# A change to a kernel

A Trainium2 kernel in Tile for eight cores. Each change is traced through the code before it is run; then its result is given, and at the end why.

## The inputs

From the reference program:

~~~python
D_MODEL = 1024
BATCH = 1
SEQ = 1024
DEPTH = 1
N_MLSTM_HEADS = 4
MLSTM_WIDTH = D_MODEL // 2
V_HEAD_DIM = MLSTM_WIDTH // N_MLSTM_HEADS
QK_HEAD_DIM = V_HEAD_DIM // 2
QK_WIDTH = N_MLSTM_HEADS * QK_HEAD_DIM
N_GATES = 4 * N_MLSTM_HEADS
CHUNK = 128
N_FOURIER_GROUPS = 4
FOURIER_WIDTH = D_MODEL - MLSTM_WIDTH
FOURIER_GROUP_DIM = FOURIER_WIDTH // N_FOURIER_GROUPS
MIX_WIDTH = MLSTM_WIDTH + FOURIER_WIDTH
IN_SPLITS = [QK_WIDTH, QK_WIDTH, MLSTM_WIDTH, MLSTM_WIDTH, FOURIER_WIDTH, N_GATES]
IN_COLS = sum(IN_SPLITS)
D_FF = 4 * D_MODEL
N_MOD = 6
ALPHA = (2 * DEPTH) ** 0.25
BETA = (8 * DEPTH) ** -0.25
LN_EPS = 1e-5
kernel_name = "hybrid_mlstm_fnet_deepnorm_adaln_block"
_first_inputs = setup_float32
_narrow_inputs = setup_float32
~~~

The reference program's inputs, by name, type and shape, before any split over the cores:

~~~text
x: bfloat16 [1, 1024, 1024]
c: bfloat16 [1, 1024]
w_ada: bfloat16 [1, 1024, 6144]
b_ada: bfloat16 [1, 6144]
w_in: bfloat16 [1, 1024, 2064]
b_gate: bfloat16 [1, 16]
mlstm_norm_w: bfloat16 [1, 512]
w_out: bfloat16 [1, 1024, 1024]
ln1_g: bfloat16 [1, 1024]
ln1_b: bfloat16 [1, 1024]
w_ff1: bfloat16 [1, 1024, 4096]
b_ff1: bfloat16 [1, 4096]
w_ff2: bfloat16 [1, 4096, 1024]
b_ff2: bfloat16 [1, 1024]
ln2_g: bfloat16 [1, 1024]
ln2_b: bfloat16 [1, 1024]
~~~

## The kernel

This version passes the check below. Parts that the changes do not touch are left out, as marked.

~~~python
import numpy as np
import ml_dtypes
import concourse.bass as bass
import concourse.tile as tile
from concourse import mybir
from concourse.libnrt import PhysicalAddress, get_dma_mask_from_physical, logical_to_physical_core_id
from concourse.kernels.custom_comms.operand import DstId, remote_transfer
F32 = mybir.dt.float32
BF = mybir.dt.bfloat16
ALU = mybir.AluOpType
ACT = mybir.ActivationFunctionType
AX = mybir.AxisListType
ALPHA = 2 ** 0.25
EPS = 1e-5
GROUP = [list(range(8))]
SHARE = {"fo": "P", "fq": "Sw", "rr": "wps", "x1p": "wp", "yy": "wp", "rx": "ln1_t", "h2": "xn", "x1": "qS", "tF": "ab", "pmf": "ab", "pmb": "wv", "tf": "ax"}
def input_shard_spec():
    all8 = ("core_a", "core_b", "hbm")
    return {
        "x": (None, all8, None),
        "w_ff1": (None, None, "hbm"),
        "b_ff1": (None, "hbm"),
        "w_ff2": (None, "hbm", None),
    }
# ... lines 25 to 37 left out
def _peer(phys):
    return phys ^ 1
def _send(cc, arm, dst_phys, src, dst, sem):
    pa = PhysicalAddress.from_phys(dst_phys)
    mask = get_dma_mask_from_physical(arm.pa.phys, dst_phys)
    cc.remote_dma_fused([remote_transfer(
        dst_ids=[DstId(rid=pa.rid, pnc=pa.pnc)], dma_engine_mask=mask,
        remote_sem=sem.sem, src=src, dst=dst)])
    return bin(mask).count("1")
def _swap(tc, cc, src, dst, sem):
    n = 0
    for arm in tc.SwitchCoreId([mybir.EngineType.Pool], n=256):
        n = _send(cc, arm, _peer(arm.pa.phys), src, dst, sem)
    trig = cc.last_trigger
    cc.wait_inc(sem, n, acquire=[dst])
    return trig
def _join(tc, cc, pairs, sem):
    n = 0
    for arm in tc.SwitchCoreId([mybir.EngineType.Pool], n=256):
        h = arm.logical % 2
        n = 0
        for src, dst in pairs:
            for phys in (_peer(arm.pa.phys), arm.pa.phys):
                n += _send(cc, arm, phys, src, dst(h), sem)
    cc.wait_inc(sem, n, acquire=[dst(h) for _, dst in pairs for h in (0, 1)])
def kernel(tc, ins, outs):
    nc = tc.nc
    V, S, G, T = nc.vector, nc.scalar, nc.gpsimd, nc.tensor
# ... lines 66 to 69 left out
    out = outs[0][0]
    pid = nc.sync.partition_id()
    head = pid // 2
    headv = nc.vector.partition_id() // 2
# ... lines 74 to 89 left out
    def after(later, earlier):
        tc.add_manual_dep(later.ins, earlier.ins.name, mybir.DependencyInfo(
            mybir.DependencyClass.Sync, mybir.DependencyReason.DATA), reason="order")
    with tc.tile_pool(name="sb", bufs=1) as sb, \
            tc.tile_pool(name="ps", bufs=8, space=bass.MemoryType.PSUM) as pp, \
            tc.manual_schedule(engines={mybir.EngineType.PE, mybir.EngineType.DVE, mybir.EngineType.Activation}):
        def bank(shape=(128, 512), dt=F32):
            return pp.tile(list(shape), dt, name="bank", tag="b")
        def st(shape, dt, name):
            return sb.tile(list(shape), dt, name=name, tag=SHARE.get(name, name))
# ... lines 100 to 103 left out
        wo = st([128, 8, 512], BF, "wo")
        wout = st([128, 8, 1024], BF, "wout")
        w1t = st([128, 8, 2048], BF, "w1t")
        w2t = st([128, 16, 1024], BF, "w2t")
# ... lines 108 to 117 left out
        epst = st([128, 1], F32, "epst")
        V.memset(epst[:], EPS)
        one1 = st([1, 128], BF, "one1")
        V.memset(one1[:], 1.0)
# ... lines 122 to 124 left out
        nc.scalar.dma_start(out=cvec[:], in_=c[0].rearrange("(p k) -> p k", k=8))
        nc.sync.dma_start(out=xs[:], in_=x)
        win_k = w_in.rearrange("(k p) n -> p k n", p=128)
        w16 = st([128, 8, 16], BF, "w16")
# ... lines 129 to 138 left out
        wsrc = w_ada.rearrange("(p k) n -> p k n", k=8)
        nc.sync.dma_start(out=wadaA[:], in_=wsrc[:, :, bass.ds(pid * 256, 256)])
        nc.gpsimd.dma_start(out=bg16[:], in_=ins["b_gate"][:, :].broadcast_to([128, 16]))
        nc.sync.dma_start(out=w16[:], in_=win_k[:, :, 2048:2064])
        wp = st([128, 8, 256], BF, "wp")
        wps = st([128, 8, 256], BF, "wps")
        nc.sync.dma_start(out=wp[:, :, 0:64], in_=win_k[:, :, bass.ds(pid * 64 + 512, 64)])
        nc.sync.dma_start(out=wp[:, :, 64:128], in_=win_k[:, :, bass.ds(pid * 64 + 1536, 64)])
        nc.sync.dma_start(out=wp[:, :, 128:192], in_=win_k[:, :, bass.ds(head * 64, 64)])
        nc.sync.dma_start(out=wp[:, :, 192:256], in_=win_k[:, :, bass.ds(head * 64 + 256, 64)])
        nc.sync.dma_start(out=badaG[:], in_=b_ada[:, bass.ds(pid * 128 + 2048, 128)])
        nc.sync.dma_start(out=badaB[:], in_=b_ada[:, bass.ds(pid * 384 + 3072, 384)])
        dft = w2t[:, 12:16, :].rearrange("p a (b c) -> p a b c", c=512)
        vaug = st([128, 8, 65], BF, "vaug")
# ... lines 153 to 169 left out
        G.tensor_copy(out=selE[64:128, :, 64:128], in_=idt[64:128, 392:400].unsqueeze(2).broadcast_to([64, 8, 64]))
        def warm(n):
            wb = bank()
            for _ in range(n):
                T.matmul(wb[:], lhsT=wz[:, 0:128], rhs=wz[:], start=True, stop=True)
        def ln_stats(src, name):
            stt = st([128, 2, 6], F32, name + "_st")
            mv = st([128, 2], F32, name + "_mv")
            rs = st([128, 1], F32, name + "_rs")
            V.bn_stats(out=stt[:, 0], in_=src[:, 0:512])
            V.bn_stats(out=stt[:, 1], in_=src[:, 512:1024])
            V.bn_aggr(out=mv[:], in_=stt[:])
            S.activation(out=rs[:], in_=mv[:, 1:2], func=ACT.Ln, bias=epst[:])
            S.activation(out=rs[:], in_=rs[:], func=ACT.Exp, scale=-0.5)
            return mv, rs
        ce = st([128, 8], F32, "ce")
        S.activation(out=ce[:], in_=cvec[:], func=ACT.Exp, scale=-1.0)
        mv, rs = ln_stats(xs, "lnx")
        V.tensor_scalar(out=ce[:], in0=ce[:], scalar1=1.0, scalar2=None, op0=ALU.add)
        V.reciprocal(out=ce[:], in_=ce[:])
        cact = st([128, 8], BF, "cact")
        V.tensor_tensor(out=cact[:], in0=ce[:], in1=cvec[:], op=ALU.mult)
        xn = st([128, 1024], BF, "xn")
        V.tensor_scalar(out=xn[:], in0=xs[:], scalar1=mv[:, 0:1], scalar2=rs[:], op0=ALU.subtract, op1=ALU.mult)
        def gemv(w, b, n, pm, ms):
            for m in ms:
                for k in range(8):
                    T.matmul(pm[:, m:m + 1], lhsT=w[:, k, m * 128:(m + 1) * 128], rhs=cact[:, k:k + 1], start=(k == 0), stop=False)
                T.matmul(pm[:, m:m + 1], lhsT=b[0:1, m * 128:(m + 1) * 128], rhs=one1[:, 0:1], start=False, stop=True)
        hown = st([128, 8, 128], BF, "hown")
        warm(2)
        cf = st([128, 5, 128], F32, "cf")
        V.tensor_copy(out=cf[:, 0:3], in_=idt[:, 0:384].rearrange("p (a b) -> p a b", a=3))
        bigm = st([128, 2, 128], BF, "bigm")
        V.tensor_scalar(out=bigm[:], in0=cf[:, 1:3], scalar1=-30000.0, scalar2=30000.0, op0=ALU.mult, op1=ALU.add)
# ... lines 205 to 218 left out
        V.tensor_copy(out=cf[:, 4], in_=idt[:, 127::-1])
        idf, triF, triB, ones, flip = [cf[:, i, :] for i in range(5)]
        negm = st([64, 16], F32, "negm")
        V.tensor_copy(out=negm[:], in_=idt[0:64, 400:416])
# ... lines 223 to 225 left out
        def mask(d):
            Mb = bank((128, 4, 128))
            T.matmul(Mb[:], lhsT=idb, rhs=bigm[:, d, :].unsqueeze(1).broadcast_to([128, 4, 128]), start=True, stop=False, skip_group_check=True)
            return Mb
        masks = {(0, 0): mask(0), (1, 1): mask(1)}
        warm(3)
        hall = [w1t[:, i, :].rearrange("p (b c) -> p b c", c=256) for i in range(4)]
        gall = st([128, 8, 16], F32, "gall")
# ... lines 234 to 236 left out
        def scale_wp(k):
            V.tensor_scalar(out=wps[:, k], in0=wp[:, k], scalar1=sc1[:, k:k + 1], scalar2=None, op0=ALU.mult)
        with tc.collective(replica_groups=GROUP, shared_outs=[h_[:] for h_ in hall] + [modA[:], gall[:]], sems=6) as cc:
            def send_h(i):
                return cc.remote_dma_broadcast_einops(hall[i][:], hown[:, 2 * i:2 * i + 2].rearrange("p k s -> p (k s)"), remote_sem=cc.sems[2 + i], repeat="R p f -> S p R f")
# ... lines 242 to 277 left out
        for d_ in (
                nc.sync.dma_start(out=wadaG[:], in_=wsrc[:, :, bass.ds(pid * 128 + 2048, 128)]),
                nc.sync.dma_start(out=wo[:, 0:4], in_=win_k[:, 0:4, 1024:1536])):
            after(d_, trig_g)
        wos = w_out.rearrange("(k p) n -> p k n", p=128)
        for k in range(8):
            G.tensor_scalar(out=hmo[:, k], in0=hown[:, k], scalar1=sc1[:, k:k + 1], scalar2=mA[:, k:k + 1], op0=ALU.mult, op1=ALU.add)
        vz = [bank((128, 4, 128)), bank((128, 4, 128))]
        qk = bank()
        def proj(k, what="qv"):
            hv = hall[k // 2][:].rearrange("p r (k s) -> p r k s", k=2)
            if "q" in what:
                T.matmul(qk[:], lhsT=wps[:, k, 128:256], rhs=hv[:, bass.ds(halfp * 4, 4), k % 2, :], start=(k == 0), stop=(k == 7))
            if "v" in what:
                for b in range(8):
                    T.matmul(vz[b // 4][:, b % 4, :], lhsT=hv[:, b, k % 2, :], rhs=wps[:, k, 0:128], start=(k == 0 and b % 4 == 0), stop=(k == 7), skip_group_check=True)
# ... lines 294 to 296 left out
        V.tensor_copy(out=gates[:].rearrange("p d g (c o) -> p c (d g) o", o=1),
                      in_=gall[:].rearrange("p c (g h) -> p c g h", h=4)[:, :, :, bass.ds(headv, 1)])
# ... lines 299 to 301 left out
        V.scalar_tensor_tensor(out=af[:], in0=fgate, scalar=-1.0, in1=fgate, op0=ALU.mult, op1=ALU.max)
        S.activation(out=af[:], in_=af[:], func=ACT.Exp, scale=-1.0)
        S.activation(out=af[:], in_=af[:], func=ACT.Ln, bias=1.0)
        lf = st([128, 2, 8], F32, "lf")
        V.scalar_tensor_tensor(out=lf[:], in0=fgate, scalar=0.0, in1=af[:], op0=ALU.min, op1=ALU.subtract)
        onesv = cf[:, 3, 0:7]
        V.tensor_tensor_scan(out=px[:, 0, 1:8], data0=onesv, data1=lf[:, 0, 0:7], initial=0.0, op0=ALU.mult, op1=ALU.add)
        V.tensor_tensor_scan(out=px[:, 1, 6::-1], data0=onesv, data1=lf[:, 1, 7:0:-1], initial=0.0, op0=ALU.mult, op1=ALU.add)
# ... lines 310 to 315 left out
        V.tensor_copy(out=Fs[:], in_=Fp[:])
        a4 = a2[:, 0:144].rearrange("p (d x) -> p d x", x=72)[:, :, 0:64].rearrange("p d (b e) -> p d b e", e=32)[:, :, :, 0:8]
        V.tensor_tensor(out=a4, in0=igate.unsqueeze(2).broadcast_to([128, 2, 2, 8]), in1=Fs[:].unsqueeze(2).broadcast_to([128, 2, 2, 8]), op=ALU.subtract)
# ... lines 319 to 325 left out
        ko = st([64, 512], BF, "ko")
        S.activation(out=ko[:], in_=qk[64:128, :], func=ACT.Identity, bias=bqk[64:128, 0:1])
        S.activation(out=qo[:], in_=qk[0:64, :], func=ACT.Identity, bias=bqk[0:64, 1:2], scale=0.125)
        Ml = st([64, 128], F32, "Ml")
        V.tensor_tensor_scan(out=Ml[:], data0=At[:], data1=zer[:], initial=0.0, op0=ALU.max, op1=ALU.max)
        dg = st([16, 16], F32, "dg")
        V.tensor_scalar(out=dg[:], in0=idf[0:16, 0:16], scalar1=Ml[0:16, 127:128], scalar2=None, op0=ALU.mult)
        Xp = bank((64, 16))
        T.matmul(Xp[:], lhsT=ones[0:16, 0:64], rhs=dg[:], start=True, stop=True)
        V.tensor_tensor(out=xm[:, 0:16], in0=Xp[:], in1=negm[:], op=ALU.add)
        pmx = st([64, 1], F32, "pmx")
        V.tensor_reduce(out=pmx[:], in_=xm[:], axis=AX.X, op=ALU.max)
        dgp = st([16, 16], F32, "dgp")
        V.tensor_scalar(out=dgp[:], in0=idf[0:16, 0:16], scalar1=pmx[0:16], scalar2=None, op0=ALU.mult)
        Md = st([64, 128], F32, "Md")
        DD = st([128, 128], BF, "DD")
        V.tensor_scalar(out=Md[:], in0=Ml[:], scalar1=pmx[:], scalar2=pmx[:], op0=ALU.max, op1=ALU.subtract)
        V.tensor_copy(out=DD[0:64], in_=Md[:])
        V.tensor_tensor(out=DD[32:64], in0=Md[32:64], in1=DD[32:64], op=ALU.subtract)
        V.tensor_copy(out=DD[64:128], in_=DD[0:64, ::-1])
# ... lines 346 to 350 left out
        V.tensor_tensor(out=exb[:], in0=a4[:, :, 0, :], in1=pmb[:].rearrange("p (d c) -> p d c", d=2), op=ALU.subtract)
# ... lines 352 to 358 left out
        S.copy(out=Atc[:], in_=At[:])
        nA = st([64, 128], F32, "nA")
        LA = st([128, 128], BF, "LA")
        qev = S.activation(out=nA[:], in_=Atc[:], func=ACT.Identity, bias=pmx[:], scale=-1.0)
        S.activation(out=LA[0:64], in_=Atc[:], func=ACT.Identity, bias=pmx[:], scale=-1.0)
        for d_ in (
                nc.sync.dma_start(out=dft[:], in_=d_t[:, :].rearrange("p (a b c) -> p a b c", a=4, b=2)),
                nc.sync.dma_start(out=cdw[:], in_=d_cd[:, :].rearrange("p (a b c) -> p a b c", a=2, b=2)),
                nc.sync.dma_start(out=wo[:, 4:8], in_=win_k[:, 4:8, 1024:1536])):
            after(d_, qev)
        V.tensor_scalar(out=Mx[0:32], in0=Ml[0:32], scalar1=pmx[0:32], scalar2=None, op0=ALU.max)
        dg2 = st([16, 2, 16], F32, "dg2")
        V.tensor_scalar(out=dg2[:, 0], in0=idf[0:16, 0:16], scalar1=Mx[0:16, 127:128], scalar2=None, op0=ALU.mult)
        V.tensor_scalar(out=dg2[:, 1], in0=idf[0:16, 0:16], scalar1=Md[0:16, 127:128], scalar2=-1.0, op0=ALU.mult, op1=ALU.mult)
        V.tensor_copy(out=Mx[64:96], in_=Mx[0:32, ::-1])
        P = st([128, 2, 8, 128], BF, "P")
        eS = st([128, 1024], BF, "eS")
        qS = st([128, 1024], BF, "qS")
        def build_P(hf, d, full=False):
            Mb = masks.pop((hf, d)) if (hf, d) in masks else mask(d)
            if full:
                T.matmul(Mb[:], lhsT=LA[:], rhs=selE[:, 4 * hf:4 * hf + 4, 64 * d:64 * d + 1].broadcast_to([128, 4, 128]), start=False, stop=False, skip_group_check=True)
            for q in range(4):
                T.matmul(Mb[:, q, :], lhsT=selE[:, 4 * hf + q, 64 * d:64 * d + 1].broadcast_to([128, 128]), rhs=DD[:], start=False, stop=(q == 3), skip_group_check=True)
            if full:
                S.activation(out=P[:, d, 4 * hf:4 * hf + 4], in_=Mb[:], func=ACT.Exp, scale=-1.0)
            else:
                for q in range(4):
                    S.activation(out=P[:, d, 4 * hf + q], in_=Mb[:, q], func=ACT.Exp, scale=-1.0, bias=exb[:, d, 4 * hf + q:4 * hf + q + 1])
        def build_eS(hf):
            eb = bank((128, 4, 128))
            for q in range(4):
                T.matmul(eb[:, q, :], lhsT=selE[:, 4 * hf + q, :], rhs=DD[:], start=True, stop=True)
            S.activation(out=eS[:, 512 * hf:512 * hf + 512], in_=eb[:].rearrange("p a b -> p (a b)"), func=ACT.Exp, scale=-1.0)
        proj(6, "v")
        build_P(0, 0)
        V.tensor_tensor(out=LA[32:64], in0=nA[32:64], in1=LA[32:64], op=ALU.subtract)
        V.tensor_copy(out=LA[64:128], in_=LA[0:64, ::-1])
# ... lines 397 to 401 left out
        V.tensor_tensor(out=ex[:, 0].rearrange("p (d c) -> p d c", d=2), in0=a4[:, :, 0, :], in1=xp[:, 0, :].rearrange("p (d c) -> p d c", d=2), op=ALU.subtract)
        V.tensor_copy(out=ex[:, 1], in_=xp[:, 1])
        V.scalar_tensor_tensor(out=ex[:, 2], in0=Fs[:].rearrange("p d c -> p (d c)"), scalar=-1.0, in1=xp[:, 2], op0=ALU.mult, op1=ALU.subtract)
        S.activation(out=ex[:], in_=ex[:], func=ACT.Exp)
# ... lines 406 to 412 left out
        for g in range(2):
            S.copy(out=zs[:, 4 * g:4 * g + 4], in_=vz[g][:, :, 64:128])
        dec = st([128, 7], F32, "dec")
        flv = exs[:, 2].rearrange("p d c -> p c d")
        G.tensor_tensor(out=zp[:, 0], in0=zs[:, 0:4], in1=zs[:, 4:8], op=ALU.add)
        G.tensor_tensor(out=zp[:, 1], in0=zs[:, 0:4], in1=zs[:, 4:8], op=ALU.subtract)
        ax = st([128, 1024], F32, "ax")
        with tc.collective(replica_groups=GROUP, shared_outs=[abr[:], hr[:], modG[:]], sems=3) as cc:
            kp = bank((128, 8, 64), BF)
            for ch in range(8):
                T.transpose(kp[:, ch, :], kT[:, ch * 128:(ch + 1) * 128], idb[0:64, 0:64])
            ks = st([128, 8, 64], BF, "ks")
            V.tensor_copy(out=ks[:], in_=kp[:])
            wv = st([128, 8, 2, 65], BF, "wv")
            for d in range(2):
                V.tensor_tensor(out=wv[:, :, d, :], in0=vaug[:], in1=exs[:, 0, d, :].unsqueeze(2).broadcast_to([128, 8, 65]), op=ALU.mult)
            V.tensor_copy(out=dec[0:64, 1:7], in_=exs[0:64, 1, 0, 1:7])
            V.tensor_copy(out=dec[64:128, 1:7], in_=exs[64:128, 1, 1, 6:0:-1])
            Ssb = st([128, 8, 128], BF, "Ssb")
            for hf in range(2):
                sp = bank((128, 4, 128))
                for q in range(4):
                    cs = slice((4 * hf + q) * 128, (4 * hf + q) * 128 + 128)
                    T.matmul(sp[:, q, :], lhsT=kT[:, cs], rhs=qT[0:64, cs], start=True, stop=True)
                S.copy(out=Ssb[:, 4 * hf:4 * hf + 4], in_=sp[:])
            build_eS(0)
            build_eS(1)
            pmg = bank((128, 1))
            gemv(wadaG, badaG, 1, pmg, (0,))
            modg = st([128, 1], F32, "modg")
            V.tensor_copy(out=modg[:], in_=pmg[:])
            i3 = cc.remote_dma_broadcast_einops(modG[:], modg[:], remote_sem=cc.sems[2], repeat="R p f -> S p (R f)")
            masks[0, 1] = mask(1)
            kv = bank((128, 7, 65))
            for i in range(7):
                T.matmul(kv[0:64, i, :], lhsT=ks[:, i, :], rhs=wv[:, i, 0, :], start=True, stop=True)
                T.matmul(kv[64:128, i, :], lhsT=ks[:, 7 - i, :], rhs=wv[:, 7 - i, 1, :], start=True, stop=True)
            bz = bank((64, 1))
            for k in range(8):
                T.matmul(bz[:], lhsT=wp[:, k, 64:128], rhs=shb[:, k:k + 1], start=(k == 0), stop=(k == 7))
            S.mul(out=bqk[0:64, 2:3], in_=bz[:], mul=32.0)
            build_P(0, 1)
            eo = [bank(), bank()]
            Es, Os = eo[0][0:64], eo[1][64:128]
            for k in range(4):
                for i, o in enumerate((Es, Os)):
                    T.matmul(o, lhsT=zp[:, i, k, :], rhs=dft[:, k, i, :], start=(k == 0), stop=(k == 3))
            def v4(ap):
                return ap.rearrange("p (r t) -> p r t", t=64)
            build_P(1, 0, True)
            modb = st([128, 16], BF, "modb")
            cc.wait_inc(cc.sems[2], i3, acquire=[modG[:]])
            S.copy(out=modb[:, 0:8], in_=modG[:])
            S.copy(out=ab[:, 0:4, 0, 0, :], in_=v4(Es[:, 0:256]))
            S.copy(out=ab[:, 4:8, 0, 0, :], in_=v4(Es[:, 256:0:-1]))
            S.copy(out=ab[:, 0, 1, 0, 1:64], in_=Es[:, 257:320])
            S.copy(out=ab[:, 1:4, 1, 0, :], in_=v4(Es[:, 320:512]))
            S.mul(out=ab[:, 4, 1, 0, 1:64], in_=Es[:, 511:448:-1], mul=-1.0)
            S.mul(out=ab[:, 5:8, 1, 0, :], in_=v4(Es[:, 448:256:-1]), mul=-1.0)
            C = st([128, 7, 65], F32, "C")
            Cb = st([128, 7, 65], BF, "Cb")
            Sw = st([128, 2, 8, 128], BF, "Sw")
            g1b = st([128, 1024], BF, "g1b")
            g2b = st([128, 1024], BF, "g2b")
            def mod_row(n0):
                gbs = []
                for hf in range(2):
                    gb = bank((128, 4, 128))
                    for q in range(4):
                        n = n0 + 4 * hf + q
                        T.matmul(gb[:, q, :], lhsT=modb[:, n:n + 1].broadcast_to([128, 128]), rhs=idb, start=True, stop=True)
                    gbs.append(gb)
                return gbs
            def mod_out(dst, gbs):
                for hf, gb in enumerate(gbs):
                    S.activation(out=dst[:, 512 * hf:512 * hf + 512], in_=gb[:].rearrange("p a b -> p (a b)"), func=ACT.Identity, bias=1.0)
            def weigh(hf, d, eng):
                return eng.tensor_tensor(out=Sw[:, d, 4 * hf:4 * hf + 4], in0=Ssb[:, 4 * hf:4 * hf + 4], in1=P[:, d, 4 * hf:4 * hf + 4], op=ALU.mult)
            weigh(0, 1, G)
            weigh(0, 0, V)
            c0 = V.tensor_copy(out=C[:, 0], in_=kv[:, 0])
            for d_ in (
                    nc.sync.dma_start(out=wout[:, 4:8], in_=wos[:, 4:8]),
                    nc.sync.dma_start(out=wout[:, 0:2], in_=wos[:, 0:2])):
                after(d_, c0)
            for i in range(1, 7):
                V.scalar_tensor_tensor(out=C[:, i], in0=C[:, i - 1], scalar=dec[:, i:i + 1], in1=kv[:, i], op0=ALU.mult, op1=ALU.add)
                if i == 3:
                    V.tensor_tensor(out=qS[:], in0=qT[:], in1=eS[:], op=ALU.mult)
                    V.tensor_copy(out=Cb[:, 0:4], in_=C[:, 0:4])
                    weigh(1, 1, V)
            V.tensor_copy(out=Cb[:, 4:7], in_=C[:, 4:7])
            w10 = weigh(1, 0, V)
            after(G.tensor_scalar(out=ax[:], in0=xs[:], scalar1=ALPHA, scalar2=None, op0=ALU.mult), w10)
            V.tensor_copy(out=ab[:, 0:4, 0, 1, :], in_=v4(Os[:, 0:256]))
            V.tensor_copy(out=ab[:, 4:8, 0, 1, :], in_=v4(Os[:, 255::-1]))
            S.copy(out=ab[:, 0:4, 1, 1, :], in_=v4(Os[:, 256:512]))
            S.activation(out=ab[:, 0, 0, 0, 0:1], in_=Es[:, 0:1], func=ACT.Identity, bias=bqk[0:64, 2:3])
            ab_done = S.mul(out=ab[:, 4:8, 1, 1, :], in_=v4(Os[:, 511:255:-1]), mul=-1.0)
            def gate_o(op_, ks_):
                for k in ks_:
                    T.matmul(op_[:], lhsT=hmo[:, k, :], rhs=wo[:, k, :], start=(k == 0), stop=(k == 7))
            hd = st([128, 8, 2, 64], BF, "hd")
            hs_ = st([128, 8, 64], BF, "hs_")
            den = st([128, 8, 2], F32, "den")
            def num(pairs):
                nb = [bank((128, 4, 65)) for _ in pairs]
                for q in range(4):
                    for (hf, d), b_ in zip(pairs, nb):
                        ch = 4 * hf + q
                        T.matmul(b_[:, q, :], lhsT=Sw[:, d, ch, :], rhs=vaug[:, ch, :], start=True, stop=(ch == 7 * d))
                    for (hf, d), b_ in zip(pairs, nb):
                        ch = 4 * hf + q
                        j = (ch - 1) if d == 0 else (6 - ch)
                        if j >= 0:
                            T.matmul(b_[:, q, :], lhsT=qS[64 * d:64 * d + 64, ch * 128:ch * 128 + 128], rhs=Cb[64 * d:64 * d + 64, j, :], start=False, stop=True)
                return nb
            def div(nm):
                for hf in range(2):
                    sl = slice(4 * hf, 4 * hf + 4)
                    for d in range(2):
                        dp = nm[hf, d][:, :, 64:65]
                        V.scalar_tensor_tensor(out=den[:, sl, d:d + 1], in0=dp, scalar=-1.0, in1=flv[:, sl, d:d + 1], op0=ALU.mult, op1=ALU.max)
                for hf in range(2):
                    sl = slice(4 * hf, 4 * hf + 4)
                    for d in range(2):
                        V.tensor_tensor(out=den[:, sl, d:d + 1], in0=nm[hf, d][:, :, 64:65], in1=den[:, sl, d:d + 1], op=ALU.max)
                V.reciprocal(out=den[:], in_=den[:])
                for ch in range(4, 8):
                    S.activation(out=hd[:, ch, 0], in_=nm[1, 0][:, ch - 4, 0:64], func=ACT.Copy, scale=den[:, ch, 0:1])
                for hf, d in ((0, 0), (0, 1), (1, 1)):
                    sl = slice(4 * hf, 4 * hf + 4)
                    V.tensor_tensor(out=hd[:, sl, d], in0=nm[hf, d][:, :, 0:64], in1=den[:, sl, d].unsqueeze(2).broadcast_to([128, 4, 64]), op=ALU.mult)
                return V.tensor_tensor(out=hs_[:], in0=hd[:, :, 0], in1=hd[:, :, 1], op=ALU.add)
            def scale_wout(k, eng, c0=0, c1=1024):
                return eng.tensor_tensor(out=wout[:, k, c0:c1], in0=wout[:, k, c0:c1], in1=g1b[:, c0:c1], op=ALU.mult)
            i1 = cc.remote_dma_broadcast_einops(abr[:], ab[:].rearrange("p r a w t -> p r (a w t)"), remote_sem=cc.sems[0], rearrange="R P S F -> S P R F")
            trig_ab = cc.last_trigger
            for d_ in (
                    nc.sync.dma_start(out=rows["mlstm_norm_w"][:], in_=ins["mlstm_norm_w"][:, :].broadcast_to([128, 512])),
                    nc.sync.dma_start(out=wout[:, 2:4], in_=wos[:, 2:4])):
                after(d_, ab_done)
            kv = bz = eo = Es = Os = None
            nm = {}
            for p_, b_ in zip([(0, 0), (1, 1)], num([(0, 0), (1, 1)])):
                nm[p_] = b_
            warm(1)
            for p_, b_ in zip([(0, 1), (1, 0)], num([(0, 1), (1, 0)])):
                nm[p_] = b_
            op_ = bank()
            gate_o(op_, range(8))
            hs_done = div(nm)
            eg = st([128, 512], F32, "eg")
            S.activation(out=eg[:], in_=op_[:], func=ACT.Exp, scale=-1.0)
            mod_out(g1b, mod_row(0))
            cc.wait_inc(cc.sems[0], i1, acquire=[abr[:]])
            i2 = cc.remote_dma_broadcast_einops(hr[:], hs_[:], remote_sem=cc.sems[1], rearrange="R P S F -> S P R F")
            trig_h = cc.last_trigger
            V.tensor_scalar(out=eg[:], in0=eg[:], scalar1=1e18, scalar2=None, op0=ALU.min)
            for k in range(2):
                scale_wout(k, V, 0, 512)
            for k in (3, 2):
                after(scale_wout(k, G), trig_h)
            cc.wait_inc(cc.sems[1], i2, acquire=[hr[:]])
        for d_ in (
                nc.sync.dma_start(out=wadaB[:], in_=wsrc[:, :, bass.ds(pid * 384 + 3072, 384)]),
                nc.sync.dma_start(out=b1r[:], in_=ins["b_ff1"][0].rearrange("(k p) -> k p", p=128)),
                nc.sync.dma_start(out=rows["ln1_g"][:], in_=ins["ln1_g"][:, :].broadcast_to([128, 1024])),
                nc.sync.dma_start(out=rows["ln1_b"][:], in_=ins["ln1_b"][:, :].broadcast_to([128, 1024]))):
            after(d_, hs_done)
        w1s = w1.rearrange("(k p) n -> p k n", p=128)
        w2s = w2.rearrange("(k p) n -> p k n", p=128)
        def load_w1(i, dep):
            after(nc.sync.dma_start(out=w1t[:, :, 512 * i:512 * i + 512], in_=w1s[:, :, 512 * i:512 * i + 512]), dep)
        load_w1(0, hs_done)
        load_w1(1, hs_done)
        yT = st([128, 8, 128], BF, "yT")
        fp = bank((128, 4, 64, 2))
        abr4 = abr[:].rearrange("p (g j) (a w t) -> p g j a t w", j=2, a=2, w=2)
        for g in range(4):
            for j in range(2):
                for q in range(2):
                    T.matmul(fp[:, g], lhsT=cdw[:, j, q, :], rhs=abr4[:, g, j, q], start=(j == 0 and q == 0), stop=(j == 1 and q == 1))
        S.copy(out=yT[:, 4:8], in_=fp[:].rearrange("p g t w -> p g (t w)"))
        sg = st([128, 512], BF, "sg")
        S.activation(out=eg[:], in_=eg[:], func=ACT.Ln, bias=1.0)
        S.activation(out=sg[:], in_=eg[:], func=ACT.Exp, scale=-1.0)
        mf = [bank(), bank()]
        for k in range(4, 8):
            for hf in range(2):
                T.matmul(mf[hf][:], lhsT=yT[:, k, :], rhs=wout[:, k, 512 * hf:512 * hf + 512], start=(k == 4), stop=(k == 7))
        tF = st([128, 1024], F32, "tF")
        def fourier(hf):
            hs = slice(512 * hf, 512 * hf + 512)
            V.tensor_tensor(out=tF[:, hs], in0=mf[hf][:], in1=g1b[:, hs], op=ALU.mult)
        hrv = hr[:].rearrange("p (h j) e -> p h (j e)", j=2)
        hst = st([128, 4, 6], F32, "hst")
        hmv = st([128, 4, 2], F32, "hmv")
        hrs = st([128, 4], F32, "hrs")
        yn = st([128, 4, 128], BF, "yn")
        for h in range(4):
            V.bn_stats(out=hst[:, h], in_=hrv[:, h])
        for h in range(4):
            V.bn_aggr(out=hmv[:, h], in_=hst[:, h])
        for k in range(2):
            scale_wout(k, V, 512, 1024)
        S.activation(out=hrs[:].unsqueeze(2), in_=hmv[:, :, 1:2], func=ACT.Ln, bias=epst[:])
        S.activation(out=hrs[:], in_=hrs[:], func=ACT.Exp, scale=-0.5)
        gate = st([128, 512], BF, "gate")
        V.tensor_tensor(out=gate[:], in0=sg[:], in1=rows["mlstm_norm_w"][:], op=ALU.mult)
        hnb = st([128, 4], F32, "hnb")
        V.scalar_tensor_tensor(out=hnb[:].unsqueeze(2), in0=hmv[:, :, 0:1], scalar=-1.0, in1=hrs[:].unsqueeze(2), op0=ALU.mult, op1=ALU.mult)
        for h in range(4):
            if h < 3:
                V.tensor_scalar(out=yn[:, h], in0=hrv[:, h], scalar1=hmv[:, h, 0:1], scalar2=hrs[:, h:h + 1], op0=ALU.subtract, op1=ALU.mult)
            else:
                S.activation(out=yn[:, h], in_=hrv[:, h], func=ACT.Identity, scale=hrs[:, h:h + 1], bias=hnb[:, h:h + 1])
        V.tensor_tensor(out=yn[:], in0=yn[:], in1=gate[:].rearrange("p (h e) -> p h e", h=4), op=ALU.mult)
        warm(3)
        yp = bank((128, 4, 128), BF)
        for h in range(4):
            T.transpose(yp[:, h, :], yn[:, h, :], idb)
        fourier(0)
        V.tensor_copy(out=yT[:, 0:4], in_=yp[:])
        fourier(1)
        XP = [slice(0, 384), slice(384, 768), slice(768, 1024)]
        for p in XP:
            (V if p.start == 768 else G).tensor_tensor(out=ax[:, p], in0=ax[:, p], in1=tF[:, p], op=ALU.add)
        mx = [bank(), bank(), bank()]
        x1p = st([128, 1024], F32, "x1p")
        def stat_tiles(name):
            return st([128, 3], F32, name + "_s"), st([128, 2], F32, name + "_q"), st([128, 6], F32, name + "_c")
        junk = st([128, 640], BF, "junk")
        def squares(src, bias, out_):
            S.activation(out=junk[:, 0:src.shape[1]], in_=src, func=ACT.Square, bias=bias, accum_out=out_)
        def rsqrt(c, q_):
            S.activation(out=c[:, 5:6], in_=q_, func=ACT.Ln, scale=1.0 / 1024, bias=c[:, 4:5])
            S.activation(out=c[:, 5:6], in_=c[:, 5:6], func=ACT.Exp, scale=-0.5)
        def minus_mean(c, s_):
            V.tensor_scalar(out=c[:, 1:2], in0=c[:, 3:4], scalar1=s_[:, 2:3], scalar2=-1.0 / 1024, op0=ALU.add, op1=ALU.mult)
        as_, aq, ac = stat_tiles("sa")
        bs_, bq, bc = stat_tiles("sc")
        ah, bh = st([128, 1], F32, "sa_h"), st([128, 1], F32, "sc_h")
        for i, p in enumerate(XP):
            w = p.stop - p.start
            for k in (0, 1, 3, 2):
                T.matmul(mx[i][:, 0:w], lhsT=yT[:, k, :], rhs=wout[:, k, p], start=(k == 0), stop=(k == 2))
            V.scalar_tensor_tensor(out=x1p[:, p], in0=ax[:, p], scalar=1.0, in1=mx[i][:, 0:w], op0=ALU.mult, op1=ALU.add, accum_out=as_[:, i:i + 1])
            if i == 0:
                V.tensor_scalar(out=ah[:], in0=as_[:, 0:1], scalar1=-1.0 / 384, scalar2=None, op0=ALU.mult)
                squares(x1p[:, p], ah[:], aq[:, 0:1])
            elif i == 2:
                V.tensor_tensor(out=ac[:, 3:4], in0=as_[:, 0:1], in1=as_[:, 1:2], op=ALU.add)
        minus_mean(ac, as_)
        squares(x1p[:, 384:1024], ac[:, 1:2], aq[:, 1:2])
        x1 = st([128, 1024], BF, "x1")
        t1 = st([128, 1024], F32, "ln1_t")
        lg = rows["ln1_g"]
        pg = slice(0, 256)
        G.tensor_tensor(out=t1[:, pg], in0=x1p[:, pg], in1=lg[:, pg], op=ALU.mult)
        def centre(p):
            V.scalar_tensor_tensor(out=t1[:, p], in0=x1p[:, p], scalar=ac[:, 1:2], in1=lg[:, p], op0=ALU.add, op1=ALU.mult)
        V.tensor_scalar(out=ac[:, 0:1], in0=aq[:, 0:1], scalar1=1024 * EPS, scalar2=1.0 / 1024, op0=ALU.add, op1=ALU.mult)
        V.tensor_scalar(out=ac[:, 2:3], in0=ac[:, 1:2], scalar1=ah[:], scalar2=(384 / 1024) ** 0.5, op0=ALU.subtract, op1=ALU.mult)
        centre(slice(256, 640))
        V.scalar_tensor_tensor(out=ac[:, 4:5], in0=ac[:, 2:3], scalar=ac[:, 2:3], in1=ac[:, 0:1], op0=ALU.mult, op1=ALU.add)
        centre(slice(640, 1024))
        rsqrt(ac, aq[:, 1:2])
        mg = st([128, 256], F32, "mg")
        G.tensor_scalar(out=mg[:], in0=lg[:, pg], scalar1=ac[:, 1:2], scalar2=None, op0=ALU.mult)
        G.tensor_tensor(out=t1[:, pg], in0=t1[:, pg], in1=mg[:], op=ALU.add)
        pm2 = bank((128, 3))
        gemv(wadaB, badaB, 3, pm2, (0, 1, 2))
        modm2 = st([128, 3], F32, "modm2")
        mev = V.tensor_copy(out=modm2[:], in_=pm2[:])
        with tc.collective(replica_groups=GROUP, shared_outs=[modB[:]], sems=1, alternate_barrier_sems=True) as cc:
            i3 = cc.remote_dma_broadcast_einops(modB[:], modm2[:], remote_sem=cc.sems[0], repeat="R p f -> S p R f")
            load_w1(2, mev)
            cc.wait_inc(cc.sems[0], i3, acquire=[modB[:]])
        mB = modB[:].rearrange("p r m -> p (r m)")
        sh2 = mB[:, 0:8]
        sc2 = st([128, 8], F32, "sc2")
        G.tensor_scalar(out=sc2[:], in0=mB[:, 8:16], scalar1=1.0, scalar2=None, op0=ALU.add)
        G.tensor_copy(out=modb[:, 8:16], in_=mB[:, 16:24])
        warm(14)
        b1p = bank((128, 16), BF)
        T.transpose(b1p[:], b1r[:], idt[0:16, 0:16])
        b1f = st([128, 16], F32, "b1f")
        g2p = mod_row(8)
        warm(2)
        for i, p in enumerate((slice(512, 640), slice(640, 1024), slice(0, 512))):
            x1_done = V.scalar_tensor_tensor(out=x1[:, p], in0=t1[:, p], scalar=ac[:, 5:6], in1=rows["ln1_b"][:, p], op0=ALU.mult, op1=ALU.add, accum_out=bs_[:, i:i + 1])
            if i == 0:
                G.tensor_scalar(out=bh[:], in0=bs_[:, 0:1], scalar1=-1.0 / 128, scalar2=None, op0=ALU.mult)
            elif i == 1:
                G.tensor_tensor(out=bc[:, 3:4], in0=bs_[:, 0:1], in1=bs_[:, 1:2], op=ALU.add)
                squares(x1[:, 512:1024], bh[:], bq[:, 0:1])
            else:
                squares(x1[:, p], bh[:], bq[:, 1:2])
        minus_mean(bc, bs_)
        V.tensor_scalar(out=bc[:, 0:1], in0=bq[:, 0:1], scalar1=1024 * EPS, scalar2=1.0 / 1024, op0=ALU.add, op1=ALU.mult)
        V.tensor_scalar(out=bc[:, 2:3], in0=bc[:, 1:2], scalar1=bh[:], scalar2=None, op0=ALU.subtract)
        V.tensor_scalar(out=bc[:, 3:4], in0=bh[:], scalar1=bc[:, 1:2], scalar2=None, op0=ALU.subtract)
        V.scalar_tensor_tensor(out=bc[:, 4:5], in0=bc[:, 2:3], scalar=bc[:, 3:4], in1=bc[:, 0:1], op0=ALU.mult, op1=ALU.add)
        rsqrt(bc, bq[:, 1:2])
        load_w1(3, x1_done)
        h2 = st([128, 1024], BF, "h2")
        for hf in range(2):
            V.tensor_scalar(out=h2[:, 512 * hf:512 * hf + 512], in0=x1[:, 512 * hf:512 * hf + 512], scalar1=bc[:, 1:2], scalar2=bc[:, 5:6], op0=ALU.add, op1=ALU.mult)
        h2T = st([128, 8, 128], BF, "h2T")
        via_v = (0, 2, 4, 6, 7)
        slot = {0: (0, 0), 1: (1, 0), 2: (2, 0), 3: (3, 0), 4: (4, 0), 6: (4, 1), 7: (4, 2), 5: (3, 1)}
        tps = [bank((128, n, 128), BF) for n in (1, 1, 1, 2, 3)]
        for k in range(8):
            T.transpose(tps[slot[k][0]][:, slot[k][1], :], h2[:, k * 128:(k + 1) * 128], idb)
        for k in range(8):
            src = tps[slot[k][0]][:, slot[k][1], :]
            if k in via_v:
                h2_done = V.tensor_scalar(out=h2T[:, k], in0=src, scalar1=sc2[:, k:k + 1], scalar2=sh2[:, k:k + 1], op0=ALU.mult, op1=ALU.add)
            else:
                S.activation(out=h2T[:, k], in_=src, func=ACT.Identity, scale=sc2[:, k:k + 1], bias=sh2[:, k:k + 1])
        S.copy(out=b1f[:], in_=b1p[:])
        mod_out(g2b, g2p)
        h2P = st([128, 8, 128], BF, "h2P")
        with tc.collective(replica_groups=GROUP, shared_outs=[h2P[:]], sems=1, alternate_barrier_sems=True) as cc:
            _swap(tc, cc, h2T[:].rearrange("p k s -> p (k s)"), h2P[:].rearrange("p k s -> p (k s)"), cc.sems[0])
        pmf = st([128, 2, 3, 128], F32, "pmf")
        pmb = st([128, 2, 3, 128], BF, "pmb")
        for h in range(2):
            V.tensor_tensor(out=pmf[:, 0, 0, 64 * h:64 * h + 64], in0=idf[:, 0:64], in1=idf[:, 64:128], op=ALU.add)
        V.tensor_tensor(out=pmf[:, 1, 0, 0:32], in0=pmf[:, 0, 0, 0:32], in1=pmf[:, 0, 0, 32:64], op=ALU.add)
        for h in range(1, 4):
            pm_done = V.tensor_copy(out=pmf[:, 1, 0, 32 * h:32 * h + 32], in_=pmf[:, 1, 0, 0:32])
        for t, w_ in ((0, 512), (1, 256)):
            V.tensor_scalar(out=pmf[:, t, 1], in0=pmf[:, t, 0], scalar1=-0.5 / 1024, scalar2=None, op0=ALU.mult)
            V.scalar_tensor_tensor(out=pmf[:, t, 2], in0=idf, scalar=0.5 / w_, in1=pmf[:, t, 1], op0=ALU.mult, op1=ALU.add)
            V.tensor_scalar(out=pmf[:, t, 1], in0=pmf[:, t, 0], scalar1=1.0 / 1024, scalar2=None, op0=ALU.mult)
        V.tensor_copy(out=pmb[:], in_=pmf[:])
        for i in range(4):
            after(nc.sync.dma_start(out=w2t[:, 4 * i:4 * i + 4], in_=w2s[:, 4 * i:4 * i + 4]), pm_done)
            if i == 3:
                after(nc.sync.dma_start(out=rows["b_ff2"][:], in_=ins["b_ff2"][:, :].broadcast_to([128, 1024])), pm_done)
        for nm in ("ln2_g", "ln2_b"):
            for h in range(2):
                after(nc.sync.dma_start(out=rows[nm][64 * h:64 * h + 64], in_=ins[nm][:, 512 * h:512 * h + 512].broadcast_to([64, 512])), pm_done)
            for h in range(4):
                after(nc.sync.dma_start(out=rows[nm + "q"][32 * h:32 * h + 32], in_=ins[nm][:, 256 * h:256 * h + 256].broadcast_to([32, 256])), pm_done)
        def scale_w2(ks_, eng):
            for k in ks_:
                eng.tensor_tensor(out=w2t[:, k], in0=w2t[:, k], in1=g2b[:], op=ALU.mult)
        def ff1(hsrc, name, act, per_group):
            r = st([128, 16, 128], BF, name)
            for q4 in range(4):
                fb = bank((128, 4, 128))
                for q, k in ([(q, k) for k in range(8) for q in range(4)] if q4 == 0 else [(q, k) for q in range(4) for k in range(8)]):
                    qq = 4 * q4 + q
                    st_ = (k == 0 and q == 0) if q4 == 0 else (k == 0)
                    T.matmul(fb[:, q, :], lhsT=w1t[:, k, qq * 128:qq * 128 + 128], rhs=hsrc[:, k, :], start=st_, stop=(k == 7), skip_group_check=(q4 == 0))
                for q in range(4):
                    qq = 4 * q4 + q
                    if q4 in act:
                        S.activation(out=r[:, qq], in_=fb[:, q], func=ACT.Relu, bias=b1f[:, qq:qq + 1])
                    else:
                        V.tensor_scalar(out=r[:, qq], in0=fb[:, q], scalar1=b1f[:, qq:qq + 1], scalar2=0.0, op0=ALU.add, op1=ALU.max)
                V.tensor_tensor(out=r[:, 4 * q4:4 * q4 + 4], in0=r[:, 4 * q4:4 * q4 + 4], in1=r[:, 4 * q4:4 * q4 + 4], op=ALU.mult)
                per_group(q4)
            return r
        scale_w2((3, 7, 11, 15), G)
        rr = st([128, 1024], F32, "rr")
        G.tensor_tensor(out=rr[:], in0=g2b[:], in1=rows["b_ff2"][:], op=ALU.mult)
        early, late = {3: (0, 1, 2)}, {0: (4, 5, 6), 1: (8, 9, 10), 3: (12, 13, 14)}
        fo = ff1(h2T, "fo", (0, 2), lambda q: scale_w2(early.get(q, ()), V))
        fq = ff1(h2P, "fq", (1, 3), lambda q: scale_w2(late.get(q, ()), V))
        rx = st([128, 2, 512], F32, "rx")
        def fill_rx(r0, n, out_):
            w = 8 * n
            for h in range(128 // n):
                V.scalar_tensor_tensor(out=out_[n * h:n * h + n], in0=x1[r0:r0 + n, w * h:w * h + w], scalar=ALPHA, in1=rr[r0:r0 + n, w * h:w * h + w], op0=ALU.mult, op1=ALU.add)
        fill_rx(0, 64, rx[:, 0])
        fill_rx(64, 32, rx[:, 1, 0:256])
        KS = list(range(14)) + [15, 14]
        def ff2(r, r0, n, yb, step=None):
            w = 8 * n
            for i, k in enumerate(KS):
                for h in range(128 // n):
                    T.matmul(yb[n * h:n * h + n], lhsT=r[:, k, r0:r0 + n], rhs=w2t[:, k, w * h:w * h + w], start=(i == 0), stop=(i == 15))
                if step is not None:
                    step(i)
        snd = st([128, 2, 512], BF, "snd")
        rcv = st([128, 2, 512], BF, "rcv")
        yy = st([128, 2, 512], F32, "yy")
        fin = st([128, 2, 512], BF, "fin")
        lc = st([128, 3, 8], F32, "lc")
        lcb = st([128, 3, 4], BF, "lcb")
        junk = st([128, 512], BF, "fjunk")
        tf = st([128, 2, 512], F32, "tf")
        class Last:
            def __init__(self, t):
                self.n = 64 if t == 0 else 32
                self.w = 8 * self.n
                cs = slice(0, 512) if t == 0 else slice(256 * t - 256, 256 * t)
                self.yy, self.rx, self.tf, self.fin = [a[:, min(t, 1), cs] for a in (yy, rx, tf, fin)]
                self.c = lc[:, t]
                self.g, self.b = [rows[nm + ("" if t == 0 else "q")] for nm in ("ln2_g", "ln2_b")]
                self.mats = (pmf if t == 2 else pmb)[:, min(t, 1)]
                self.parts = 1 if t == 2 else 2
                self.cb = lcb[:, t]
                self.sc = 0.5 / self.w ** 0.5
            def rows(self, yb):
                c = self.c
                V.scalar_tensor_tensor(out=self.yy, in0=yb, scalar=1.0, in1=self.rx, op0=ALU.mult, op1=ALU.add, accum_out=c[:, 0:1])
                if self.parts == 1:
                    return
                V.tensor_scalar(out=c[:, 1:2], in0=c[:, 0:1], scalar1=-self.sc / self.w, scalar2=None, op0=ALU.mult)
                S.activation(out=junk[:, 0:self.w], in_=self.yy, func=ACT.Square, scale=self.sc, bias=c[:, 1:2], accum_out=c[:, 2:3])
                self.split(0, 0)
            def split(self, i, o):
                if self.parts == 2:
                    V.tensor_copy(out=self.cb[:, o:o + 1], in_=self.c[:, i:i + 1])
                    V.tensor_tensor(out=self.cb[:, o + 1:o + 2], in0=self.c[:, i:i + 1], in1=self.cb[:, o:o + 1], op=ALU.subtract)
            def joined(self, out_, mat, i, o):
                for n in range(self.parts):
                    T.matmul(out_, lhsT=self.mats[:, mat, :], rhs=self.c[:, i:i + 1] if self.parts == 1 else self.cb[:, o + n:o + n + 1], start=(n == 0), stop=(n == self.parts - 1))
            def means(self):
                c = self.c
                mp = bank((128, 2))
                if self.parts == 1:
                    self.joined(mp[:, 0:1], 1, 0, 0)
                    V.tensor_scalar(out=c[:, 4:5], in0=mp[:, 0:1], scalar1=shf[:, 0:1], scalar2=None, op0=ALU.subtract)
                    V.tensor_scalar(out=c[:, 5:6], in0=mp[:, 0:1], scalar1=-1.0, scalar2=shf[:, 0:1], op0=ALU.mult, op1=ALU.add)
                    V.tensor_copy(out=c[:, 3:4], in_=mp[:, 0:1])
                    V.scalar_tensor_tensor(out=c[:, 5:6], in0=c[:, 4:5], scalar=c[:, 5:6], in1=epst[:], op0=ALU.mult, op1=ALU.add)
                    V.scalar_tensor_tensor(out=self.tf, in0=self.yy, scalar=c[:, 3:4], in1=self.g[:], op0=ALU.subtract, op1=ALU.mult)
                    return
                for i in range(2):
                    self.joined(mp[:, i:i + 1], 1 + i, 0, 0)
                V.tensor_copy(out=c[:, 3:5], in_=mp[:])
                V.scalar_tensor_tensor(out=c[:, 5:6], in0=c[:, 4:5], scalar=c[:, 4:5], in1=c[:, 2:3], op0=ALU.mult, op1=ALU.add)
                self.split(5, 2)
            def centre(self):
                c = self.c
                V.scalar_tensor_tensor(out=self.tf, in0=self.yy, scalar=c[:, 3:4], in1=self.g[:], op0=ALU.subtract, op1=ALU.mult)
            def finish(self):
                c = self.c
                vp = bank((128, 1))
                self.joined(vp[:], 0, 2 if self.parts == 1 else 5, 2)
                S.activation(out=c[:, 6:7], in_=vp[:], func=ACT.Ln, bias=c[:, 5:6] if self.parts == 1 else epst[:], scale=self.w / 256.0)
                S.activation(out=c[:, 7:8], in_=c[:, 6:7], func=ACT.Exp, scale=-0.5)
            def result(self):
                c = self.c
                V.scalar_tensor_tensor(out=self.fin, in0=self.tf, scalar=c[:, 7:8], in1=self.b[:], op0=ALU.mult, op1=ALU.add)
# ... lines 864 to 867 left out
        def arms(tc_, n=256):
            for arm in tc_.SwitchCoreId([mybir.EngineType.Pool], n=n):
                rank = arm.logical % 8
                base = arm.logical - rank
                yield arm, rank, (lambda r, base=base, arm=arm: logical_to_physical_core_id(base + r, arm.node_id_4 & 1, trn_type="TRN2"))
        def bits(phys, r):
            return bin(get_dma_mask_from_physical(phys(r), phys(0))).count("1")
        with tc.collective(replica_groups=GROUP, shared_outs=[rcv[:], fA[:], fB[:], fC[:]], sems=11, alternate_barrier_sems=True) as cc:
            def collect(last, dst, sems, local=None):
                n, w = last.n, last.w
                per = 128 // n
                for arm, rank, phys in arms(tc):
                    mask = get_dma_mask_from_physical(arm.pa.phys, phys(0))
                    on = [i for i in range(16) if mask >> i & 1]
                    pa = PhysicalAddress.from_phys(phys(0))
                    p0 = n * (rank % per)
                    cc.remote_dma_fused([remote_transfer(
                        dst_ids=[DstId(rid=pa.rid, pnc=pa.pnc)], dma_engine_mask=sum(1 << i for i in on[h::per]), remote_sem=sems[rank * len(sems) // 8].sem,
                        src=last.fin[n * h:n * h + n], dst=dst[p0:p0 + n, rank // per, w * h:w * h + w]) for h in range(per)], **({} if local is None else {'local_sem': local}))
            def receive(last, dst, sems):
                per = 128 // last.n
                for arm, rank, phys in arms(tc):
                    if rank == 0:
                        for g in range(2):
                            m = 4 // per
                            cc.wait_inc(sems[g], sum(bits(phys, r) for r in range(4 * g, 4 * g + 4)), acquire=[dst[:, m * g:m * g + m]])
            def step(k):
                if k == 7:
                    la.means()
                    la.centre()
# ... lines 898 to 921 left out
            def join(t, l_):
                V.scalar_tensor_tensor(out=l_.rx, in0=l_.rx, scalar=1.0, in1=rcv[:, 1, 256 * t:256 * t + 256], op0=ALU.mult, op1=ALU.add, **({"accum_out": shf[:, 2:3]} if t == 1 else {}))
            def middle():
                mp = bank((128, 1))
                for n in range(2):
                    T.matmul(mp[:], lhsT=pmb[:, 1, 1, :], rhs=lcb[:, 2, n:n + 1], start=(n == 0), stop=(n == 1))
                V.tensor_copy(out=shf[:, 0:1], in_=mp[:])
                V.tensor_scalar(out=shf[:, 1:2], in0=mp[:], scalar1=-lc_.sc, scalar2=None, op0=ALU.mult)
            def step_b(k):
                if k == 8:
                    lb.means()
                if k == 12:
                    middle()
# ... lines 935 to 943 left out
            lb.result()
            S.activation(out=junk[:, 0:256], in_=lc_.yy, func=ACT.Square, scale=lc_.sc, bias=shf[:, 1:2], accum_out=lc_.c[:, 2:3])
            collect(lb, fB, cc.sems[6:8])
            receive(lb, fB, cc.sems[6:8])
# ... lines 948 to 952 left out
        for g in range(4):
            nc.sync.dma_start(out=outv[0:64, 2 * g:2 * g + 2].rearrange("t r c -> r t c"), in_=fA[:, g])
        for r0, f in ((64, fB), (96, fC)):
            for g in range(2):
                (nc.sync, nc.scalar)[g].dma_start(out=outv[r0:r0 + 32, 4 * g:4 * g + 4].rearrange("t r c -> r t c"), in_=f[:, g])
~~~

## The check

Each version is built for the chip and then run in the instruction-level simulator with its race detector on. The run must end, and the outputs must be finite and agree with the reference within bounds. A version can fail by a data race, a semaphore race, a deadlock, NaN or inf, wrong values, a read of memory that it has not written, or a refusal by the build. The simulator fills memory that was never written with NaN and refuses most reads of bytes that still belong to an earlier tile. Tile gives a tile its slot at its first write; tiles of one tag take their slots in the order in which the code first writes them, while other ready work may be reordered; a deadlock over slots is found when the kernel is built. The race detector takes semaphore waits and drains, with what follows from them, as order. Queue order serves between TensorE's matmuls and transposes, except in the row-tile case below; on another engine it does not order a compute instruction's write after an earlier compute instruction's read, whatever the distance. It also counts as data races, when nothing orders them, two engines on one PSUM bank and 32-partition quadrant, reads included; two matmuls from different row tiles of one tiling mode into one bank and quadrant; and two Pool instructions in which different Q7 cores both read or both write the same 16 partitions, the cores being counted from each operand's start partition. A wait on an engine's compute instruction covers its earlier compute instructions. Most reads of SBUF or PSUM bytes last written under another tensor's name are refused, padding included.

## Change 1, to the kernel above

~~~diff
--- before.py
+++ after.py
@@ -550,7 +550,7 @@
             trig_ab = cc.last_trigger
             for d_ in (
                     nc.sync.dma_start(out=rows["mlstm_norm_w"][:], in_=ins["mlstm_norm_w"][:, :].broadcast_to([128, 512])),
-                    nc.sync.dma_start(out=wout[:, 2:4], in_=wos[:, 2:4])):
+                    nc.sync.dma_start(out=wout[:, 3], in_=wos[:, 3])):
                 after(d_, ab_done)
             kv = bz = eo = Es = Os = None
             nm = {}
@@ -562,6 +562,7 @@
             op_ = bank()
             gate_o(op_, range(8))
             hs_done = div(nm)
+            after(nc.sync.dma_start(out=wout[:, 2], in_=wos[:, 2]), hs_done)
             eg = st([128, 512], F32, "eg")
             S.activation(out=eg[:], in_=op_[:], func=ACT.Exp, scale=-1.0)
             mod_out(g1b, mod_row(0))
@@ -569,8 +570,7 @@
             i2 = cc.remote_dma_broadcast_einops(hr[:], hs_[:], remote_sem=cc.sems[1], rearrange="R P S F -> S P R F")
             trig_h = cc.last_trigger
             V.tensor_scalar(out=eg[:], in0=eg[:], scalar1=1e18, scalar2=None, op0=ALU.min)
-            for k in range(2):
-                scale_wout(k, V, 0, 512)
+            scale_wout(0, V, 0, 512)
             for k in (3, 2):
                 after(scale_wout(k, G), trig_h)
             cc.wait_inc(cc.sems[1], i2, acquire=[hr[:]])
@@ -593,9 +593,9 @@
             for j in range(2):
                 for q in range(2):
                     T.matmul(fp[:, g], lhsT=cdw[:, j, q, :], rhs=abr4[:, g, j, q], start=(j == 0 and q == 0), stop=(j == 1 and q == 1))
+        S.activation(out=eg[:], in_=eg[:], func=ACT.Ln, bias=1.0)
         S.copy(out=yT[:, 4:8], in_=fp[:].rearrange("p g t w -> p g (t w)"))
         sg = st([128, 512], BF, "sg")
-        S.activation(out=eg[:], in_=eg[:], func=ACT.Ln, bias=1.0)
         S.activation(out=sg[:], in_=eg[:], func=ACT.Exp, scale=-1.0)
         mf = [bank(), bank()]
         for k in range(4, 8):
@@ -614,8 +614,8 @@
             V.bn_stats(out=hst[:, h], in_=hrv[:, h])
         for h in range(4):
             V.bn_aggr(out=hmv[:, h], in_=hst[:, h])
-        for k in range(2):
-            scale_wout(k, V, 512, 1024)
+        scale_wout(1, V, 0, 512)
+        scale_wout(0, V, 512, 1024)
         S.activation(out=hrs[:].unsqueeze(2), in_=hmv[:, :, 1:2], func=ACT.Ln, bias=epst[:])
         S.activation(out=hrs[:], in_=hrs[:], func=ACT.Exp, scale=-0.5)
         gate = st([128, 512], BF, "gate")
@@ -628,12 +628,13 @@
             else:
                 S.activation(out=yn[:, h], in_=hrv[:, h], func=ACT.Identity, scale=hrs[:, h:h + 1], bias=hnb[:, h:h + 1])
         V.tensor_tensor(out=yn[:], in0=yn[:], in1=gate[:].rearrange("p (h e) -> p h e", h=4), op=ALU.mult)
-        warm(3)
+        warm(1)
         yp = bank((128, 4, 128), BF)
         for h in range(4):
             T.transpose(yp[:, h, :], yn[:, h, :], idb)
         fourier(0)
         V.tensor_copy(out=yT[:, 0:4], in_=yp[:])
+        scale_wout(1, V, 512, 1024)
         fourier(1)
         XP = [slice(0, 384), slice(384, 768), slice(768, 1024)]
         for p in XP:
@@ -710,9 +711,9 @@
             else:
                 squares(x1[:, p], bh[:], bq[:, 1:2])
         minus_mean(bc, bs_)
-        V.tensor_scalar(out=bc[:, 0:1], in0=bq[:, 0:1], scalar1=1024 * EPS, scalar2=1.0 / 1024, op0=ALU.add, op1=ALU.mult)
         V.tensor_scalar(out=bc[:, 2:3], in0=bc[:, 1:2], scalar1=bh[:], scalar2=None, op0=ALU.subtract)
         V.tensor_scalar(out=bc[:, 3:4], in0=bh[:], scalar1=bc[:, 1:2], scalar2=None, op0=ALU.subtract)
+        V.tensor_scalar(out=bc[:, 0:1], in0=bq[:, 0:1], scalar1=1024 * EPS, scalar2=1.0 / 1024, op0=ALU.add, op1=ALU.mult)
         V.scalar_tensor_tensor(out=bc[:, 4:5], in0=bc[:, 2:3], scalar=bc[:, 3:4], in1=bc[:, 0:1], op0=ALU.mult, op1=ALU.add)
         rsqrt(bc, bq[:, 1:2])
         load_w1(3, x1_done)
~~~

### Trace

1. The hunks, in order.
- Hunk 1: the load `wout[:, 2:4]` after `ab_done` becomes `wout[:, 3]` from `wos[:, 3]`.
- Hunk 2: a new sync-queue load of `wout[:, 2]`, ordered after `hs_done`, stands inside the collective, before `eg`.
- Hunk 3: inside the collective, V scales only k=0, columns 0:512. The k=1 half is removed here.
- Hunk 4: the ACT `Ln` on `eg` moves ahead of the copy of `fp` into `yT[:, 4:8]`.
- Hunk 5: after `bn_aggr`, V scales k=1 columns 0:512 and k=0 columns 512:1024.
- Hunk 6: `warm(3)` becomes `warm(1)`, and `scale_wout(1, V, 512, 1024)` is placed between the copy into `yT[:, 0:4]` and `fourier(1)`.
- Hunk 7: the V write of `bc[:, 0:1]` moves after the writes of columns 2 and 3.

2. Hunk 1: is every row of `wout` still loaded once? The loads are `wout[:, 4:8]` and `wout[:, 0:2]` after `c0`, `wout[:, 3]` after `ab_done`, and `wout[:, 2]` after `hs_done`. That is {4,5,6,7}, {0,1}, {3}, {2}: all eight, without overlap. `wout` is [128, 8, 1024], so `wout[:, 3]` is [128, 1024]. `wos` is the `p k n` view of `w_out`, so `wos[:, 3]` is [128, 1024] with a contiguous last dim of 1024 elements. Both slowest dims are 128, the partition comes from dim 0, and no cast occurs, so an SP-issued DMA is legal. The shapes agree.

3. Hunk 2: does `hs_done` exist and have an instruction to wait on? `hs_done = div(nm)` stands on the line before, and `div` returns `V.tensor_tensor(out=hs_[:], ...)`. The same name is already passed to `after` for `wadaB` and `load_w1(0, hs_done)`. `after` reads `earlier.ins.name`, which that result has.

4. Hunk 2: who reads row 2, and does it wait? The first reader is `for k in (3, 2): after(scale_wout(k, G), trig_h)`, whose k=2 trip reads and writes `wout[:, 2, 0:1024]`. It comes after the load in program order and names the same tile, so a read-after-write dependency is recorded from the DMA to the Pool instruction. The Trainium skill's DMA page says a DMA's data has landed only at the full completion increment; the generated wait uses that semaphore. Without the manual edge the DMA would still be a tracked producer, so its later start cannot expose unwritten bytes. The k=3 trip has row 3's load as producer in the same way.

5. Hunk 2: can the later load close a cycle? The chain is: `hs_done` on V, then the SP load, then the Pool scale of k=2, then `mx` matmuls with k=2. Going back from `hs_done`: `div` needs `nm`, which needs `Sw`, `vaug`, `qS` and `Cb`; V's in-order predecessors include the `C` scan, the `qS` multiply, the copies into `Cb` and `ab`, and the `weigh` calls. None of these reads `wout[:, 2]`. The loads that `gate_o` needs, `wo[:, 0:4]` and `wo[:, 4:8]`, hang on `trig_g` and `qev`, both earlier. On SP the new load has older loads ahead waiting on `c0` and `ab_done`, and neither depends on `hs_done`. SP entries behind it, `wadaB`, `b1r` and so on, also wait on `hs_done`. No cycle within one core.

6. Across cores: could Pool, held at the k=2 scale, stop a peer? The Pool order written is: broadcast i1, wait on `cc.sems[0]`, broadcast i2 giving `trig_h`, scale 3, scale 2, wait on `cc.sems[1]`. The i2 sends are triggered before either scale, since both are `after(..., trig_h)`. A peer's wait on `sems[1]` needs only the i2 sends. i2 itself reads `hs_`, the output of `hs_done`, so the load's edge to `hs_done` waits for nothing that the send did not already need. A slow load delays only this core. The waits and the counts i1, i2 and i3 are untouched, so no semaphore meaning changes.

7. Hunks 3, 5 and 6: is each half scaled exactly once before use? k=0 gets 0:512 in the collective and 512:1024 after `bn_aggr`. k=1 gets 0:512 after `bn_aggr` and 512:1024 after the `yT` copy. k=2 and k=3 get all columns on G. Rows 4 to 7 stay unscaled, and `fourier` multiplies `mf` by `g1b` instead. The readers are `T.matmul(mx[i][:, 0:w], ..., rhs=wout[:, k, p])`. For i=0, p=0:384 reads only first halves; for i=1, p=384:768 crosses both; for i=2, p=768:1024 reads second halves. All these follow the last scale in the code, so each matmul depends on the right writers. No value is scaled twice or missed.

8. Operands of the moved scales: `g1b` is filled by `mod_out(g1b, mod_row(0))` before the collective's end, on ACT, and both its halves come first in program order. `wout[:, 0:2]` is loaded after `c0`. All three operands start at partition 0 in SBUF, so the Trainium skill's Vector page on two SBUF inputs in different quadrants does not apply. The exact in-place form, output equal to `in0`, is that of the other scales. G may be scaling rows 3 and 2 at the same time; V works on rows 0 and 1, disjoint bytes, with `g1b` only read.

9. V order near PSUM: does inserting the scale between the `yT` copy and `fourier(1)` trap a bank? `fourier(1)` reads `mf[1]`, written by finished `T` work on k=4..7. The scale reads no PSUM and waits only on a load and ACT work long before. The bank of `mf[1]` is freed later in time but after the same chain. The `mx` banks, first written after it, may wait for that release; the release needs only V progress, which needs no `mx`. No bank cycle.

10. Hunk 6, `warm(1)`: `warm` calls `bank()` once before its loop, so one bank is taken for n=3 or n=1. The loop still runs once, so the tile is written. The sequence of first writes on tag "b" is unchanged. `wb` is read by nothing; each matmul is start and stop.

11. Hunk 4: `eg` is written by ACT `Exp`, clamped by V with `min` 1e18, then read by `Ln`. The `Ln` still follows the clamp in program order, so it gets that V wait. `Ln(1+eg)` precedes `Exp(scale=-1)` into `sg`, order kept. The copy of `fp` into `yT[:, 4:8]` shares no bytes with `eg`, and its readers, the `mf` matmuls, remain behind it. ACT waiting for V's clamp ahead of the copy cannot deadlock: the clamp depends on the earlier `Exp`, not on `fp` or `yT`. After the clamp, V has `scale_wout(0, V, 0, 512)` and then `bn_stats` on `hr`, none needed by the `Ln`.

12. Hunk 7: does anything between use column 0? `bc[:, 2:3]` reads column 1 and `bh`; `bc[:, 3:4]` reads `bh` and column 1. Column 0 is read only by the `scalar_tensor_tensor` into column 4, as `in1`, which still follows. `minus_mean(bc, bs_)` has read the old column 3 before it is overwritten, as earlier. The producer of column 0 now directly precedes its consumer. The Trainium skill warns that the drain does not make a same-engine read-after-write safe on the Vector engine; the dependency is recorded between the two accesses to `bc`, so a semaphore wait is generated. `bq[:, 0:1]` comes from the ACT `squares` of columns 512:1024, earlier in the code. Values are identical, and `rsqrt` reads columns 4 and `bq[:, 1:2]` unchanged.

13. Weighing: no hunk adds a tag, a shape, a bank or a semaphore. The riskiest new access is the late DMA into `wout[:, 2]`, read and rewritten by Pool; it is closed by the load standing before `for k in (3, 2)` in the code, so the Pool scale waits on its completion. The second is the late scale of `wout[:, 1, 512:1024]`, closed by its place before the `mx` loop. The lines left out do not touch these rows in any printed evidence. The forecast is that the version passes, the change being one of timing.

Verdict before the run: it passes the check (chance of passing: 94 in 100).

### Result

The version passed the check.

## Why change 1 passed

A near version read memory that it had not written, or went out of bounds:

~~~text
concourse.bass_interp.WorkerFailure: Worker process crashed during simulation: 3 (exit code 1), 6 (exit code 1), 7 (exit code 1), 8 (exit code 1)
Worker 3 raised RuntimeError: Attempt to read data for sbuf tensor wout_115 (id: 10) accessed memory that's uninitialized
(The other workers' errors are in this exception's `raised`, and on stderr.)
~~~

From that version to this one:

~~~diff
--- before.py
+++ after.py
@@ -563,4 +563,5 @@
             gate_o(op_, range(8))
             hs_done = div(nm)
+            after(nc.sync.dma_start(out=wout[:, 2], in_=wos[:, 2]), hs_done)
             eg = st([128, 512], F32, "eg")
             S.activation(out=eg[:], in_=op_[:], func=ACT.Exp, scale=-1.0)
@@ -575,5 +576,4 @@
             cc.wait_inc(cc.sems[1], i2, acquire=[hr[:]])
         for d_ in (
-                nc.sync.dma_start(out=wout[:, 2], in_=wos[:, 2]),
                 nc.sync.dma_start(out=wadaB[:], in_=wsrc[:, :, bass.ds(pid * 384 + 3072, 384)]),
                 nc.sync.dma_start(out=b1r[:], in_=ins["b_ff1"][0].rearrange("(k p) -> k p", p=128)),
~~~

The place that could most easily have broken is row 2 of `wout`, whose load was moved behind `hs_done`. Its first reader is the k=2 trip of `for k in (3, 2): after(scale_wout(k, G), trig_h)`, which reads and rewrites all 1024 columns.

The line that keeps it right is `after(nc.sync.dma_start(out=wout[:, 2], in_=wos[:, 2]), hs_done)`, standing in the code before that loop. A tile access depends on the writers traced before it, so the Pool scale takes the load as its producer and waits for its completion. The edge to `hs_done` only delays the load's start.

The near version issued the same load, with the same edge, at the head of the list that holds `wadaB`, after the scale. The scale then had no writer of row 2 to wait for. Its simulator error says `wout_115` was read while uninitialized. The message does not name the reader or the row; but the two versions differ only in where that load stands, and between the two places the Pool scale of row 2 is the only instruction that touches that row, so it is the reader.

The remaining edits keep each half of rows 0 and 1 scaled once before the `mx` matmuls, keep `Ln` after the clamp, and keep `bc[:, 0:1]` written before its only reader. The deciding rule comes from the code's trace order and the language's dependency tracking.

On a chip. No chip run of this version is shown, and a pass in the simulator leaves that open.

The trace in hindsight. The forecast was right. Step 4 decided it: the load of row 2 is traced before the scale that reads it, and step 13 names that as the riskiest access.

Step 6 is false where it says "The Pool order written is: broadcast i1, wait on `cc.sems[0]`" and ends the list with a wait on `cc.sems[1]`: `cc.wait_inc` there executes nothing and holds no engine; later accesses of `abr` and `hr` wait. Its sentence "A slow load delays only this core" is false too: a late k=2 scale delays the `mx` matmuls and so this core's later sends, the swap of `h2T` among them, for which a peer's accesses wait. Its conclusion that no peer is stopped still stands.

The pass settles the cycle questions of steps 5, 6 and 9 for the simulator. Steps 2, 7 and 13 assume that the left-out lines neither load nor scale a row of `wout`; those lines are not printed.

To carry over. When a load is moved later, check that its `dma_start` still stands in the code before the first instruction that reads those bytes; an `after` edge on the load delays it but does not make an earlier-traced reader wait.
